# A change to a kernel

A Trainium2 kernel in raw Bass for eight cores. Each change is traced through the code before it is run; then its result is given, and at the end why.

## The inputs

From the reference program:

~~~python
D_MODEL = 1024
BATCH = 16
SEQ = 2048
DEPTH = 2
N_META = 16
POOL_WINDOWS = (2, 4, 8, 16)
POOL_GROUP = 128
POOL_WIDTH = POOL_GROUP * len(POOL_WINDOWS)
N_HEADS = 16
QK_NOPE = 64
QK_ROPE = 32
V_DIM = 64
Q_RANK = 256
KV_RANK = 128
QK_DIM = QK_NOPE + QK_ROPE
ATT_WIDTH = N_HEADS * V_DIM
SM_SCALE = QK_DIM ** -0.5
ROPE_THETA = 10000.0
Q_BLOCK = 128
D_FF = -(-8 * D_MODEL // (3 * 256)) * 256
NORM_EPS = 1e-6
MASK_VALUE = -1e30
IN_SIZES = (POOL_WIDTH, Q_RANK, KV_RANK, QK_ROPE, D_MODEL, D_MODEL)
D_IN = POOL_WIDTH + Q_RANK + KV_RANK + QK_ROPE + 2 * D_MODEL
IN_OFFSETS = (POOL_WIDTH,
              POOL_WIDTH + Q_RANK,
              POOL_WIDTH + Q_RANK + KV_RANK,
              POOL_WIDTH + Q_RANK + KV_RANK + QK_ROPE,
              POOL_WIDTH + Q_RANK + KV_RANK + QK_ROPE + D_MODEL)
kernel_name = "hybrid_pool_mla_gated_block"
def setup_inputs(seed: int = 0) -> dict:
    key = jax.random.key(seed)
    ks = jax.random.split(key, 20)
    def w(k, shape, fan_in):
        return jax.random.normal(k, shape, jnp.float32) * (fan_in ** -0.5)
    def gain(k, shape):
        return 1.0 + 0.05 * jax.random.normal(k, shape, jnp.float32)
    return {
        "x": jax.random.normal(ks[0], (BATCH, SEQ, D_MODEL), jnp.float32),
        "meta_tokens": jax.random.normal(ks[1], (N_META, D_MODEL), jnp.float32),
        "norm_mix_g": gain(ks[2], (DEPTH, D_MODEL)),
        "w_in": w(ks[3], (DEPTH, D_MODEL, D_IN), D_MODEL),
        "pool_w": w(ks[4], (DEPTH, len(POOL_WINDOWS), POOL_GROUP, POOL_GROUP), POOL_GROUP),
        "pool_scale": gain(ks[5], (DEPTH, POOL_WIDTH)),
        "q_norm_g": gain(ks[6], (DEPTH, Q_RANK)),
        "kv_norm_g": gain(ks[7], (DEPTH, KV_RANK)),
        "w_uq": w(ks[8], (DEPTH, Q_RANK, N_HEADS * QK_DIM), Q_RANK),
        "w_ukv": w(ks[9], (DEPTH, KV_RANK, N_HEADS * (QK_NOPE + V_DIM)), KV_RANK),
        "w_pa": w(ks[10], (DEPTH, POOL_WIDTH, D_MODEL), POOL_WIDTH),
        "w_pb": w(ks[11], (DEPTH, ATT_WIDTH, D_MODEL), ATT_WIDTH),
        "w_o": w(ks[12], (DEPTH, D_MODEL, D_MODEL), D_MODEL),
        "norm_ffn_g": gain(ks[13], (DEPTH, D_MODEL)),
        "w_gate": w(ks[14], (DEPTH, D_MODEL, D_FF), D_MODEL),
        "w_up": w(ks[15], (DEPTH, D_MODEL, D_FF), D_MODEL),
        "w_down": w(ks[16], (DEPTH, D_FF, D_MODEL), D_FF),
        "final_norm_g": gain(ks[17], (D_MODEL,)),
    }
~~~

## The kernel

This version passes the check below. Parts that the changes do not touch are left out, as marked.

~~~python
import collections
import numpy as np
from contextlib import ExitStack
import concourse.bass as bass
import concourse.mybir as mybir
from concourse.bass_utils import run_bass_kernel_spmd
F32 = mybir.dt.float32
BF16 = mybir.dt.bfloat16
AF = mybir.ActivationFunctionType
ALU = mybir.AluOpType
D = 1024
KC = 8
NM = 16
SEQ = 2048
L = NM + SEQ
LP = 17 * 128
NS = 2
NCORES = 8
DEPTH = 2
NH = 16
DFF = 2816
FC = DFF // 128
EPS = 1e-6
SM_SCALE = 96 ** -0.5
POOL_W = (2, 4, 8, 16)
NT_LAYER = 34
TW = 4096
KT = [(128 * i, 128) for i in range(17)]
T512 = [(0, 512), (512, 512), (1024, 512), (1536, 512), (2048, 16)]
QB = [(0, 512), (512, 512), (1024, 512), (1536, 512), (2048, 16)]
VW = 66
BLK = 344
NB = 6
NSPAN = 3
SPAN = 2 * BLK
NPT = 6
LAG = 5
SM_GMIX, SM_GFFN, SM_PSC, SM_QG, SM_KVG, SM_GFIN, SM_N = 0, 8, 16, 20, 22, 23, 31
FIRST = [(s, i) for s in range(NS) for i in range(NB)]
LAT_ENDS = 7
SPANS = [(s, l, sp) for l in range(DEPTH) for s in range(NS) for sp in range(NSPAN)]
def blocks_of(t0, n):
    return range(t0 // BLK, (min(t0 + n, L) - 1) // BLK + 1)
PASSES = [(0, (0, 1)), (0, (2, 3, 4)), (1, tuple(range(5))), (2, tuple(range(5))), (3, tuple(range(5)))]
VISITS = [(p, n, hd, qbs) for p, (n, qbs) in enumerate(PASSES) for hd in range(NH)]
# ... lines 46 to 58 left out
TILES, TILE_SPAN = attention_tiles()
def key_parts(v):
    return (0, 1) if VISITS[v][3] == (0, 1) else (0, 1, 2, 3, 4)
def value_parts(v):
    return (0,) if VISITS[v][3] == (0, 1) else (0, 1, 2)
def final_projection(v):
    return "v", v, value_parts(v)[-1]
def mm_ns(n, cols):
    return n * (cols / 2.4 + 2.5)
class Plan:
    def __init__(self):
# ... lines 70 to 72 left out
        self.tile_of = {}
        self.weights = self.weight_order()
        self.place_weights()
        self.asked = self.taken = 0
        self.dring = self.sring = self.pring = self.tring = 0
        self.pv_no = {}
        self.valued = 0
        self.turns = []
        self.turned = collections.defaultdict(list)
        self.deep = True
        self.held = {}
        self.lanes = {"z": collections.deque(), "n": collections.deque(), "p": collections.deque()}
        self.lane_order = ["z", "n", "p"]
        self.now = self.credit = 0.0
        self.rate = 0.7
        self.squares_due = []
        self.marks = {"q": "", "k": ""}
        self.lay_out()
        self.count()
    def count(self):
        self.nth, self.nth_of = {}, {}
        kinds, of = collections.Counter(), collections.Counter()
        for st in self.steps:
            kinds[st[0]] += 1
            of[st[:2]] += 1
            assert st not in self.nth, st
            self.nth[st] = kinds[st[0]]
            self.nth_of[st] = of[st[:2]]
    @staticmethod
    def weight_order():
        order = [(0, TW, ("z", 1, 0, NB - 1, 3)), (3, TW, ("u", 0, 3, 1))]
# ... lines 104 to 114 left out
    def place_weights(self):
        ends = [LAT_ENDS, -1, -1]
        self.buffer, self.before, self.turn_of = [0], [None], [1]
        holder, turns = [0, None, None], [1, 0, 0]
        for t in range(1, len(self.weights)):
            b = min(range(3), key=lambda i: ends[i])
            self.buffer.append(b)
            self.before.append(holder[b])
            turns[b] += 1 + self.mixed(t)
            self.turn_of.append(turns[b])
            holder[b] = t
            ends[b] = t
    def mixed(self, t):
        return self.weights[t][2][0] == "pb"
    def ask(self, most):
        while self.asked < min(len(self.weights), most):
            p = self.before[self.asked]
            if p is not None and self.weights[p][2] not in self.emitted:
                return
            self.emit(("w", self.buffer[self.asked], self.asked))
            self.asked += 1
    def take(self, idx, name, most=3):
        t = self.taken
        assert self.weights[t][0] == idx, (t, self.weights[t], idx)
        self.taken += 1
        self.ask(t + most)
        assert self.asked > t
        self.tile_of[name] = t
    def emit(self, step):
        assert step not in self.emitted, step
        self.emitted.add(step)
        self.steps.append(step)
    def release(self, b):
        if b in self.held:
            self.emit(self.held.pop(b))
    def group(self, *step):
        b = 5 + self.dring % (2 if self.deep else 3)
        self.dring += 1
        if step[0] != "fu":
            for x in list(self.held):
                self.release(x)
        self.release(b)
        self.in_bank(b, step)
        self.emit(step)
        return b
    def in_bank(self, b, name):
        self.uses[b] += 1
        self.use[name] = (b, self.uses[b])
    def put(self, lane, steps, mark=None, after=0.0):
        for cost, st in steps:
            self.lanes[lane].append((self.now + after, cost, st))
        if mark is not None:
            self.lanes[lane].append((self.now + after, 0.0, mark))
    def pop(self, lane):
        t, cost, st = self.lanes[lane].popleft()
        if st.__class__ is tuple:
            self.emit(st)
        elif st.__class__ is not str:
            st()
        return cost
    def passed(self, c):
        self.now += c
        self.credit += self.rate * c
        while self.credit > 0.0:
            ready = [n for n in self.lane_order if self.lanes[n] and self.lanes[n][0][0] <= self.now]
            if not ready:
                self.credit = 0.0
                return
            self.credit -= self.pop(ready[0])
    def upto(self, mark):
        for n in self.lane_order:
            if any(x[2] == mark for x in self.lanes[n]):
                while self.lanes[n][0][2] != mark:
                    self.pop(n)
                self.pop(n)
    def flush(self):
        for n in self.lane_order:
            while self.lanes[n]:
                self.pop(n)
    def weave(self, main, fill, lead=1.0):
        tot_m = sum(x[0] for x in main if x[0].__class__ is float) or 1.0
        tot_f = sum(x[0] for x in fill if x[0].__class__ is float) or 1.0
# ... lines 197 to 224 left out
        def begin():
            if v % 4 == 0 and v and v // 4 + 1 < len(VISITS) // 4:
                self.emit(("wa", (v // 4 + 1) % 2, v // 4 + 1))
            if hd < 2:
                self.emit(("kr", v))
        def v_unit(vg):
            return (8 * 29.0 if vg < 2 else 29.0, lambda: self.group("v", v, vg))
# ... lines 232 to 242 left out
    def attention(self, v0, v1, ahead, drain):
        def score(t):
            b = (0, 1, 2, 7)[self.sring % (4 if self.deep else 3)]
            self.sring += 1
            self.in_bank(b, ("score", t))
            self.emit(("score", t))
        def values(t):
            v, qb, ki, first, final = TILES[t]
            hd = VISITS[v][2]
            if first:
                self.pv_no[v, qb] = self.pring
                self.in_bank(3 + self.pring % 2, ("pv", v, qb))
                self.pring += 1
            self.emit(("values", t))
            if final:
                self.emit(("finish", v, qb))
                if hd % 2 == 1:
                    self.turns.append([6, v, qb])
        def turn(v, qb):
            r = self.tring % 2
            self.tring += 1
            self.group("turn", r, v, qb)
            self.turned[VISITS[v][1], qb].append((r, v))
        def later(t):
            while self.valued < t:
                values(self.valued)
                self.valued += 1
        def step(t):
            later(t - LAG + 1)
            if t < TILE_SPAN[v1 - 1][1]:
                score(t)
            for x in self.turns:
                x[0] -= 1
            while self.turns and self.turns[0][0] <= 0:
                turn(*self.turns.pop(0)[1:])
        def rest():
            while self.turns:
                turn(*self.turns.pop(0)[1:])
        def tile_cost(t):
            v, qb, ki, first, final = TILES[t]
            return 17 * 27.0 if ki is None else mm_ns(1, 512 - max(0, ki * 128 - QB[qb][0]))
        def value_cost(t):
            v, qb, ki, first, final = TILES[t]
            return 17 * 29.0 if ki is None else 29.0 * (4 - max(0, ki - QB[qb][0] // 128))
# ... lines 287 to 289 left out
            nxt = self.projections(v + 1) if v + 1 < v1 or ahead else []
            total = len(nxt)
            for t in range(begin, end):
                units.append((tile_cost(t) + (value_cost(t - LAG) if t >= LAG else 0.0), lambda t=t: step(t)))
                while nxt and (t - begin + 1) * (total + 1) > (total - len(nxt) + 0.5) * (end - begin):
                    units.append(nxt.pop(0))
            assert not nxt
        if drain:
            for t in range(end, end + LAG):
                units.append((value_cost(t - LAG), lambda t=t: step(t)))
            units.append((0.0, rest))
        return units
    def square(self, e, b, m):
        self.emit(("sq", b, e, m))
    def square_late(self, e, b, m):
        while self.squares_due:
            self.square(*self.squares_due.pop(0))
        if b is not None:
            self.squares_due.append((e, b, m))
    def norm(self, e, b):
        self.group("sum", e, b)
        return [(520.0, ("nrm", b, e, c)) for c in range(KC)]
    def latents(self, s, l, i, split):
        units = []
        def soon(lane_mark, steps):
            self.marks[lane_mark] = "%s%d_%d_%d" % (lane_mark, s, l, i)
            self.put("z", steps, self.marks[lane_mark], 2500.0)
        def z_unit(j):
            self.upto(self.marks["q" if j < 2 else "k"])
            self.group("z", s, l, i, j)
            if split and j in (1, 2):
                self.emit(("zsq", s, l, i, j - 1))
        def q_norm():
            if split:
                self.emit(("zsq", s, l, i, 2))
            self.group("qn", s, l, i)
            soon("q", [(590.0, ("cq", s, l, i, j)) for j in range(2)])
        def k_norm():
            self.group("kn", s, l, i)
            soon("k", [(590.0, ("ck", s, l, i)), (2100.0, ("rope", s, l, i))])
# ... lines 330 to 334 left out
    def load_x(self, m):
        s, i = FIRST[m]
        if (s, i) == (1, 0):
            self.emit(("meta", 1, "lat"))
        self.emit(("ld_m", i % 2, s, i))
    def normed_first(self, m):
        s, i = FIRST[m]
        self.emit(("st_n", i % 2, s, 0, i))
        if m + 2 < len(FIRST):
            self.load_x(m + 2)
        else:
            self.emit(("ld_h", i % 2, 0))
# ... lines 347 to 356 left out
        def squares(i):
            for m in range(KC):
                self.square(("mix", 0, i), i % 2, m)
        def sums(i):
            self.put("n", self.norm(("mix", 0, i), i % 2))
        def normed(i):
            self.flush()
            self.normed_first(i)
            if i == 0:
                do(("consts", 1))
# ... lines 367 to 390 left out
        def sums(m):
            s, i = FIRST[m]
            self.put("n", self.norm(("mix", s, i), i % 2), None, 3000.0)
            self.put("n", [(0.0, lambda: self.normed_first(m))], "h%d" % m)
        def squares(m):
            s, i = FIRST[m]
            out = []
            for c in range(KC):
                out += [(0.0, lambda c=c: self.square(("mix", s, i), i % 2, c)), ("gap", 450.0)]
            return out
        def begin(m):
            return [(mm_ns(KC, BLK), lambda: sums(m))]
# ... lines 403 to 417 left out
    def folds(self):
        def scale():
            for l in range(DEPTH):
                self.emit(("fold_w", l))
        units = [(0.0, scale)]
        for l in range(DEPTH):
            for g in range(4):
                for half in range(2):
                    units.append((mm_ns(1, 512), lambda l=l, g=g, half=half: self.group("fold", l, g, half)))
            units.append((0.0, lambda l=l: self.emit(("st_w", l))))
        return units
    def load_span(self, kind, k):
        for b in range(2):
            self.emit((kind, b, k))
    def u_units(self, k):
        s, l, sp = SPANS[k]
        def start():
            self.take(l * NT_LAYER + 3, ("u", k))
            self.emit(("halo", k))
        def unit(b, g):
            self.group("u", k, g, b)
            if b == 1:
                self.put("p", [(1650.0, ("scan", k, g))], None, 1500.0)
                self.put("p", [(1400.0, ("pool", k, g))], "p%d_%d" % (k, g))
        return [(0.0, start)] + [(mm_ns(KC, BLK), lambda b=b, g=g: unit(b, g)) for g in range(4) for b in range(2)]
# ... lines 443 to 445 left out
        def pooled():
            for g in range(4):
                self.upto("p%d_%d" % (k, g))
# ... lines 449 to 455 left out
    def wo_units(self, k):
        s, l, sp = SPANS[k]
        def start():
            for i in range(2):
                self.take(l * NT_LAYER + 12 + i, ("wo", k, i))
        def job(b, m):
            self.group("wo", k, b, m)
            self.square_late(("ffn", k, b), b, m)
            if b == 1 and m == 1:
                self.put("n", self.norm(("ffn", k, 0), 0), None, 3000.0)
        c = mm_ns(KC, BLK)
        return [(0.0, start)] + [(c * (1.5 if b else 1.0), lambda b=b, m=m: job(b, m), c) for b in range(2) for m in range(KC)]
    def ffn_units(self, k):
        s, l, sp = SPANS[k]
        at = {}
        def start(i):
            self.take(l * NT_LAYER + 14 + i, ("ffn", k, i))
        def gate_mm(c, b):
            at["bank"] = self.group("fg", k, c, b)
        def gate_out(c, b):
            self.emit(("ft", k, c, b))
            self.held[at["bank"]] = ("fp", k, c, b)
        def gate(c, b):
            gate_mm(c, b)
            gate_out(c, b)
        def up(c, b):
            x = at["bank"]
            self.group("fu", k, c, b)
            self.release(x)
            self.emit(("ff", k, c, b))
        def job(c, b):
            return [(mm_ns(KC, BLK), lambda: gate(c, b)), (mm_ns(KC, BLK), lambda: up(c, b))]
        def late():
            gate_mm(0, 0)
            self.square_late(None, None, None)
            gate_out(0, 0)
            self.put("n", self.norm(("ffn", k, 1), 1), None, 3000.0)
        out = [(0.0, lambda: (start(0), start(1), self.flush()))]
        first = []
        for b in range(2):
            for c in range(4):
                first += job(c, b)
        out += [(c * 1.5, f, c) for c, f in [(mm_ns(2 * KC, BLK), late)] + first[1:8]] + [(0.0, self.flush)] + first[8:]
        for i in range(2, FC // 2):
            out.append((0.0, lambda i=i: start(i)))
            for cc in range(2):
                for b in range(2):
                    out += job(2 * i + cc, b)
        return out
    def down_units(self, k):
        s, l, sp = SPANS[k]
        def job(b, m):
            if b == 0:
                self.take(l * NT_LAYER + 25 + m, ("dn", k, m))
            self.group("dn", k, m, b)
            self.square_late(("out", k, b), b, m)
        return [(mm_ns(FC, BLK), lambda b=b, m=m: job(b, m)) for m in range(KC) for b in range(2)]
    def turn_units(self, k):
# ... lines 514 to 516 left out
        def norm(b):
            self.square_late(None, None, None)
            self.put("n", self.norm(("out", k, b), b), None, 3000.0)
            def stores():
                if last:
                    do(("st_o", b, k))
                else:
                    do(("st_n", b, s, l + 1, 2 * sp + b))
                    do(("st_h", b, k))
                if k + 1 < len(SPANS):
                    do(("ld_h", b, k + 1))
            self.put("n", [(0.0, stores)], "n%d_%d" % (k, b))
# ... lines 529 to 533 left out
        def ready(b):
            return [(0.0, lambda: self.upto("n%d_%d" % (k, b)))]
# ... lines 536 to 540 left out
        def cost(u):
            return u[1] if u[0] == "gap" else u[0] if u[0].__class__ is float else 0.0
        tot = [sum(map(cost, z)) or 1.0 for z in (x, y)]
        at, done, out = [0, 0], [0.0, 0.0], []
# ... lines 545 to 557 left out
    def load_b(self, k):
        s, l, sp = SPANS[k]
        for b in range(2):
            for qb in self.query_blocks(2 * sp + b):
                if len(self.turned[l * NS + s, qb]) < KC:
                    return False
        self.load_span("ld_b", k)
        return True
    @staticmethod
    def query_blocks(i):
        return [qb for qb, (q0, qn) in enumerate(QB) if q0 < (i + 1) * BLK and q0 + qn > i * BLK]
# ... lines 569 to 585 left out
    def turns_out(self, k):
        return [(c * 2.5, f, c) for c, f in self.turn_units(k)]
    def tokens(self, n):
        out = [("after", lambda: self.load_b(n * NSPAN))]
        for k in range(n * NSPAN, (n + 1) * NSPAN):
            out += self.body(k) + self.turns_out(k)
        return out + [(0.0, self.flush)]
    def lay_out(self):
        self.first_alone(3)
        self.emit(("fold_ld",))
        self.ask(2)
        pre = [(0.0, lambda: self.load_span("ld_n", 0))]
        pre += self.u_units(0) + [(0.0, self.flush)]
        for c, f in self.projections(0):
            f()
        self.weave(self.attention(0, 16, True, False), self.early_latents(3, 6, True) + self.folds() + self.early_latents(6, 9, False) + pre)
        self.deep = False
        body = self.body(0, self.early_latents(9, 12, False))
        self.weave(self.attention(16, 32, True, False), body)
        fill = self.turns_out(0) + self.body(1) + self.turns_out(1) + self.body(2) + self.turns_out(2)
        self.weave(self.attention(32, 48, False, True), fill, 1.03)
        for c, f in self.projections(48):
            f()
        self.weave(self.attention(48, 64, False, True), self.tokens(1), 1.03)
        for c, f in self.projections(64):
            f()
        self.weave(self.attention(64, 80, False, True), self.tokens(2), 1.03)
        self.rate = 1.0
        self.lane_order = ["z", "p", "n"]
        self.weave([], self.tokens(3))
    def lat_norm(self, s, l, i):
        return ("mix", s, i) if l == 0 else ("out", SPANS.index((s, l - 1, i // 2)), i % 2)
    def normed(self, e, b):
        return self.nth[("nrm", b, e, KC - 1)]
class Engine:
    def __init__(self, eng):
        self.do = eng
        self.seen = {}
    def wait_ge(self, sem, value):
        if self.seen.get(sem.name, 0) < value:
            self.seen[sem.name] = value
            self.do.wait_ge(sem, value)
def masked(qb, ki):
    return ki is None or ki * 128 >= QB[qb][0]
def build_program():
    nc = bass.Bass("TRN2", target_bir_lowering=False)
    dram = lambda n, s, d, k: nc.dram_tensor(n, s, d, kind=k).ap()
# ... lines 633 to 645 left out
    P = Plan()
    use, nth, nth_of = P.use, P.nth, P.nth_of
    mask_nth = {}
    for st in P.steps:
# ... lines 650 to 656 left out
    with ExitStack() as st_:
        sbt = lambda n, s, d: st_.enter_context(nc.sbuf_tensor("sb_" + n, s, d))
        sem = lambda n: st_.enter_context(nc.semaphore(n))
        sems = lambda n, k: [sem("%s%d" % (n, i)) for i in range(k)]
        rope = sbt("rope", [128, L], F32)
        ones = sbt("ones", [128, 128], BF16)
# ... lines 663 to 667 left out
        WB = [sbt("wb%d" % i, [128, TW], BF16) for i in range(3)]
        WA = [sbt("wa%d" % i, [128, 1536], BF16) for i in range(2)]
# ... lines 670 to 677 left out
        PT = [sbt("pt%d" % i, [128, 512], BF16) for i in range(NPT)]
# ... lines 679 to 695 left out
        UW = 16 + SPAN
        U = reg[:, 32 * BLK:32 * BLK + 4 * UW].rearrange("p (g t) -> p g t", g=4)
# ... lines 698 to 701 left out
        nx = nx_t[:, :].rearrange("p (b c t) -> p b c t", b=2, c=KC)
# ... lines 703 to 710 left out
        rt_t = sbt("rt", [32, 2 * BLK], F32)
        rt = [rt_t[:, i * BLK:(i + 1) * BLK] for i in range(2)]
        PS = [st_.enter_context(nc.psum_tensor("ps%d" % i, [128, 512], F32)) for i in range(8)]
        ps_full, ps_out = sems("ps_full", 8), sems("ps_out", 8)
        w_in, wa_in = sems("w_in", 3), sems("wa_in", 2)
        h_in, hn_in, bx_in, x_in = sems("h_in", 2), sems("hn_in", 2), sems("bx_in", 2), sems("x_in", 4)
        meta_in, smalls_in, rope_in = sem("meta_in"), sem("smalls_in"), sem("rope_in")
        invc_in, ident_in, poolw_in = sem("invc_in"), sem("ident_in"), sems("poolw_in", DEPTH)
        wpa_in, fold_scaled, fold_stored = sems("wpa_in", DEPTH), sem("fold_scaled"), sems("fold_stored", DEPTH)
        n_stored, h_stored, b_stored = sems("n_stored", 2), sems("h_stored", 2), sems("b_stored", 2)
        init_done, meta_done, kr_done, rc_done = sem("init_done"), sem("meta_done"), sem("kr_done"), sem("rc_done")
        nrm_done, cq_done, ck_done = sem("nrm_done"), sem("cq_done"), sem("ck_done")
        rt_done, rope_done = sem("rt_done"), sem("rope_done")
        halo_done, scan_done, fix_done, pool_done = sem("halo_done"), sem("scan_done"), sem("fix_done"), sem("pool_done")
        merged_done = sem("merged_done")
        sq_done, zsq_done, rstd_done = sem("sq_done"), sem("zsq_done"), sem("rstd_done")
        rq_done, rk_done, ft_done = sem("rq_done"), sem("rk_done"), sem("ft_done")
        mask_done = sem("mask_done")
        block = st_.enter_context(nc.Block())
        def full(name):
            b, u = use[name]
            return ps_full[b], u
        def out(name):
            b, u = use[name]
            return ps_out[b], u
        def sm(l, col):
            return smalls[:, l * SM_N + col: l * SM_N + col + 1]
        def weights(name):
            t = P.tile_of[name]
            b = P.buffer[t]
            return WB[b], (w_in[b], 16 * P.turn_of[t])
        def attn(n):
            return n % NS, n // NS
        def on_act(st):
            p = VISITS[st[2] if st[0] == "turn" else st[1]][0]
            return p >= 2 or p == 0 and st[0] != "k"
        def block_cols(i):
            return max(i * BLK, NM), (i + 1) * BLK
        def q_done(s, l, t0, w):
            return cq_done, nth[("cq", s, l, blocks_of(t0, w)[-1], 1)]
        def kv_done(s, l, t0, w):
            return ck_done, nth[("ck", s, l, blocks_of(t0, w)[-1])]
        def h_loaded(k, b):
            return h_in[b], 16 * (5 + b + k + 1)
        def wsum_of(k):
            s, l, sp = SPANS[k]
            return 0 if l == DEPTH - 1 and (s, sp) != (0, 0) else 1
        @block.tensor
        def _(eng):
            pe = Engine(eng)
            def chain(o, pairs):
                for i, (a, c) in enumerate(pairs):
                    ins = pe.do.matmul(o, a, c, start=i == 0, stop=i == len(pairs) - 1)
                return ins
            for st in P.steps:
# ... lines 766 to 777 left out
                if kind == "q":
                    t0, w = T512[i]
                    pe.wait_ge(*q_done(s, l, t0, w))
                    chain(ps[:, :w], [(wa[:, off + c * 128:off + (c + 1) * 128], cqn[s][:, c, t0:t0 + w])
                                      for c in range(2)]).then_inc(ps_full[bank], 1)
                elif kind == "k":
                    t0, w = T512[i]
                    pe.wait_ge(*kv_done(s, l, t0, w))
                    chain(ps[:, :w], [(wa[:, off + 256:off + 384], ckvn[s][:, t0:t0 + w])]).then_inc(ps_full[bank], 1)
                elif kind == "v":
                    kts = KT[8 * i:8 * i + 8]
                    pe.wait_ge(init_done, 1)
                    pe.wait_ge(*kv_done(s, l, kts[0][0], len(kts) * 128))
                    for j, (k0, kn) in enumerate(kts):
                        ins = pe.do.matmul(ps[:kn, j * 64:(j + 1) * 64], ckvn[s][:, k0:k0 + kn], wa[:, off + 320:off + 384],
                                           start=True, stop=True)
                    ins.then_inc(ps_full[bank], 1)
                elif kind == "score":
                    v, qb, ki, first, final = TILES[st[1]]
# ... lines 797 to 807 left out
                    else:
# ... lines 809 to 812 left out
                        ins = pe.do.matmul(ps[:, :qn - c0], KhT[f][:, k0:k0 + 128], QhT[f][:, q0 + c0:q0 + qn],
                                           start=True, stop=True)
                    ins.then_inc(ps_full[bank], 1)
                elif kind == "values":
                    t = st[1]
# ... lines 818 to 841 left out
                    if final:
                        ins.then_inc(ps_full[bank], 1)
                elif kind == "turn":
                    _, r, v, qb = st
                    pe.wait_ge(*out(("pv", v, qb)))
                    pe.wait_ge(ident_in, 16)
                    if qb == 4:
                        ins = pe.do.matmul(ps[:, 0:16], bp[0:16, 16, :], ident[0:16, 0:16], start=True, stop=True)
                    else:
                        for u in range(4):
                            ins = pe.do.matmul(ps[:, u * 128:(u + 1) * 128], bp[:, qb * 4 + u, :], ident[:, :],
                                               start=True, stop=True)
                    ins.then_inc(ps_full[bank], 1)
                elif kind == "sum":
                    _, e, b = st
                    pe.wait_ge(init_done, 1)
                    pe.wait_ge(sq_done, nth[("sq", b, e, KC - 1)])
                    chain(ps[:, :BLK], [(ones[:, :], nx[:, b, m, :]) for m in range(KC)]).then_inc(ps_full[bank], 1)
                elif kind == "z":
                    _, s, l, i, j = st
                    wt, loaded = weights(("lat", s, l, i // 2))
                    wv = wt[:, :].rearrange("p (k c) -> p k c", k=KC)
                    pe.wait_ge(*loaded)
                    pe.wait_ge(nrm_done, P.normed(P.lat_norm(s, l, i), i % 2))
                    chain(ps[:, :BLK], [(wv[:, c, j * 128:(j + 1) * 128], nx[:, i % 2, c, :])
                                        for c in range(KC)]).then_inc(ps_full[bank], 1)
                elif kind == "qn":
                    _, s, l, i = st
                    if ("zsq", s, l, i, 1) in nth:
                        pe.wait_ge(zsq_done, nth[("zsq", s, l, i, 1)])
                    else:
                        pe.wait_ge(*out(("z", s, l, i, 1)))
                        pe.wait_ge(*out(("z", s, l, i, 0)))
                    chain(ps[:, :BLK], [(ones[:, :], sqq[0][:, :]), (ones[:, :], sqq[1][:, :])]).then_inc(ps_full[bank], 1)
                elif kind == "kn":
                    _, s, l, i = st
                    if ("zsq", s, l, i, 2) in nth:
                        pe.wait_ge(zsq_done, nth[("zsq", s, l, i, 2)])
                    else:
                        pe.wait_ge(*out(("z", s, l, i, 2)))
                    chain(ps[:, :BLK], [(ones[:, :], sqq[2][:, :])]).then_inc(ps_full[bank], 1)
                elif kind == "u":
                    _, k, g, b = st
# ... lines 885 to 888 left out
                    chain(ps[:, :BLK], [(wv[:, c, g * 128:(g + 1) * 128], hn[:, b, c, :])
                                        for c in range(KC)]).then_inc(ps_full[bank], 1)
                elif kind == "fold":
                    _, l, g, half = st
                    pe.wait_ge(fold_scaled, l + 1)
                    pe.wait_ge(wpa_in[l], 16)
                    chain(ps[:, :], [(poolw[:, l, g, :], wpa[l][:, g, half * 512:(half + 1) * 512])]).then_inc(ps_full[bank], 1)
                elif kind in ("ga", "gb", "pa", "pb"):
                    _, k, j, b = st
# ... lines 898 to 907 left out
                    else:
                        wv = wt[:, 2048:3072].rearrange("p (k c) -> p k c", k=8)
                        pe.wait_ge(bx_in[b], 16 * nth_of[("ld_b", b, k)])
                        ins = chain(ps[:, :BLK], [(wv[:, c, :], bx[:, b, c, :]) for c in range(8)])
                    ins.then_inc(ps_full[bank], 1)
                elif kind == "wo":
                    _, k, b, m = st
# ... lines 915 to 918 left out
                    chain(ps[:, :BLK], [(wv[:, c, m % 4 * 128:(m % 4 + 1) * 128], merged[:, c, b * BLK:(b + 1) * BLK])
                                        for c in range(KC)]).then_inc(ps_full[bank], 1)
                elif kind in ("fg", "fu"):
                    _, k, c, b = st
# ... lines 923 to 925 left out
                    pe.wait_ge(nrm_done, P.normed(("ffn", k, b), b))
                    chain(ps[:, :BLK], [(wv[:, i, :], hn[:, b, i, :]) for i in range(KC)]).then_inc(ps_full[bank], 1)
                elif kind == "dn":
                    _, k, m, b = st
                    wt, loaded = weights(("dn", k, m))
                    wv = wt[:, :FC * 128].rearrange("p (k c) -> p k c", k=FC)
                    pe.wait_ge(*loaded)
                    pe.wait_ge(*out(("fu", k, FC - 1, b)))
                    chain(ps[:, :BLK], [(wv[:, c, :], actT[:, c, b * BLK:(b + 1) * BLK])
                                        for c in range(FC)]).then_inc(ps_full[bank], 1)
        @block.scalar
        def _(eng):
            act = Engine(eng)
            stored = [0, 0]
            def fn(o, i, f, **kw):
                return act.do.activation(out=o, in_=i, func=f, **kw)
            for st in P.steps:
# ... lines 943 to 948 left out
                elif kind == "score":
                    t = st[1]
                    v, qb, ki, first, final = TILES[t]
                    cols = 272 if ki is None else QB[qb][1] - max(0, ki * 128 - QB[qb][0])
                    act.wait_ge(*full(st))
                    fn(PT[t % NPT][:, :cols], ps[:, :cols], AF.Exp, scale=SM_SCALE).then_inc(ps_out[bank], 1)
                elif kind == "k" and on_act(st):
                    _, v, i = st
                    t0, w = T512[i]
                    act.wait_ge(*full(st))
                    fn(KhT[v % 2][0:64, t0:t0 + w], ps[0:64, :w], AF.Copy).then_inc(ps_out[bank], 1)
                elif kind == "v" and on_act(st):
                    _, v, i = st
                    cnt = len(KT[8 * i:8 * i + 8])
                    act.wait_ge(*full(st))
                    fn(Vh[v % 2][:, 8 * i:8 * i + cnt, 0:64], ps[:, :cnt * 64].rearrange("p (k d) -> p k d", k=cnt),
                       AF.Copy).then_inc(ps_out[bank], 1)
                elif kind == "turn" and on_act(st):
                    _, r, v, qb = st
                    qn = QB[qb][1]
                    act.wait_ge(b_stored[r], 16 * (nth_of[st] - 1))
                    act.wait_ge(*full(st))
                    fn(bst[r][:, :qn], ps[:, :qn], AF.Copy).then_inc(ps_out[bank], 1)
                elif kind == "sq":
                    _, b, e, m = st
                    if e[0] == "ffn":
                        act.wait_ge(*out(("wo", e[1], b, m)))
                    elif e[0] == "out":
                        act.wait_ge(*out(("dn", e[1], m, b)))
                    else:
                        _, s, i = e
                        if i == 0:
                            act.wait_ge(meta_done, 4 if s == 0 else 5)
                        if (s, i) == (0, 0):
                            act.wait_ge(x_in[m // 2], 16)
                        else:
                            act.wait_ge(h_in[b], 16 * nth_of[("ld_m", b, s, i)])
                        if i >= 2:
                            act.wait_ge(*full(("z", s, 0, i - 2, 3)))
                        elif s == 1:
                            act.wait_ge(*full(("z", 0, 0, NB - 2 + i, 3)))
                    act.wait_ge(n_stored[b], 16 * stored[b])
                    fn(nx[:, b, m, :], h[:, b, m, :], AF.Square).then_inc(sq_done, 1)
                elif kind in ("sum", "qn", "kn"):
                    if kind == "sum":
                        r, n, done = rstd[st[2]], D, rstd_done
                    else:
                        r, n, done = (rq, 256, rq_done) if kind == "qn" else (rk, 128, rk_done)
                    act.wait_ge(*full(st))
                    fn(r[:, :], ps[:, :BLK], AF.Ln, scale=1.0 / n, bias=EPS).then_inc(ps_out[bank], 1)
                    act.wait_ge(*out(st))
                    fn(r[:, :], r[:, :], AF.Exp, scale=-0.5).then_inc(done, 1)
                elif kind == "z":
                    _, s, l, i, j = st
                    if j < 3 and ("zsq", s, l, i, 0) not in nth:
                        act.wait_ge(*((cq_done, nth[("cq", s, l, i, 0)] - 1) if j < 2 else (ck_done, nth[("ck", s, l, i)] - 1)))
                        act.wait_ge(*full(st))
                        fn(zb[:, j, :], ps[:, :BLK], AF.Copy)
                        fn(sqq[j][:, :], ps[:, :BLK], AF.Square).then_inc(ps_out[bank], 1)
                elif kind == "zsq":
                    _, s, l, i, j = st
                    act.wait_ge(*out(("z", s, l, i, j)))
                    fn(sqq[j][:, :], zb[:, j, :], AF.Square).then_inc(zsq_done, 1)
                elif kind == "u":
                    _, k, g, b = st
                    if k:
                        act.wait_ge(pool_done, nth[("pool", k - 1, g)])
                    act.wait_ge(*full(st))
                    lo = 16 + b * BLK
                    fn(U[:, g, lo:lo + BLK], ps[:, :BLK], AF.Copy).then_inc(ps_out[bank], 1)
                elif kind in ("ga", "gb"):
                    _, k, j, b = st
                    s, l, sp = SPANS[k]
                    if j:
                        act.wait_ge(merged_done, nth[("pb", k, j - 1, b)])
                    else:
                        if k:
                            act.wait_ge(merged_done, nth[("pb", k - 1, KC - 1, b)])
                        if b == 0 and wsum_of(k) == 1:
                            act.wait_ge(pool_done, nth[("pool", k, 3)])
                    act.wait_ge(*full(st))
                    o = 0 if kind == "ga" else BLK
                    fn(eab[b][:, o:o + BLK], ps[:, :BLK], AF.Tanh, scale=0.5).then_inc(ps_out[bank], 1)
                elif kind == "ft":
                    _, k, c, b = st
                    z = nth[("ff", k, c, b)] - 1
                    if z >= 2:
                        act.wait_ge(*out(("fu",) + ffn_order[z - 2]))
                    act.wait_ge(*full(("fg", k, c, b)))
                    fn(sg[z % 2][:, :], PS[use[("fg", k, c, b)][0]][:, :BLK], AF.Tanh, scale=0.5).then_inc(ft_done, 1)
        @block.vector
        def _(eng):
            dve = Engine(eng)
            def tt(o, a, c, op):
                return dve.do.tensor_tensor(out=o, in0=a, in1=c, op=op)
            def stt(o, a, s, c, op0, op1):
                return dve.do.scalar_tensor_tensor(out=o, in0=a, scalar=s, in1=c, op0=op0, op1=op1)
            def copy(o, a):
                return dve.do.tensor_copy(out=o, in_=a)
# ... lines 1048 to 1053 left out
            for st in P.steps:
# ... lines 1055 to 1062 left out
                elif kind == "meta":
                    _, b, k = st
                    if k == "lat":
                        dve.wait_ge(nrm_done, P.normed(("mix", 0, NB - 2), 0))
                    else:
                        dve.wait_ge(*h_loaded(k, 0))
# ... lines 1069 to 1106 left out
                    r = P.pv_no[v, qb] % 2
                    o = v % 2 * 64
                    dve.wait_ge(*full(("pv", v, qb)))
                    if qb == 4:
                        dve.do.reciprocal(out=rc[r][0:16, 0:1], in_=PS[bank][0:16, 64:65]).then_inc(rc_done, 1)
                        dve.wait_ge(rc_done, nth[st])
                        ins = dve.do.tensor_scalar(out=bp[0:16, 16, o:o + 64], in0=PS[bank][0:16, 0:64],
                                                   scalar1=rc[r][0:16, 0:1], scalar2=None, op0=ALU.mult)
                    else:
                        v = PS[bank][:, 0:260].rearrange("p (u d) -> p u d", u=4)
                        dve.do.reciprocal(out=rc[r][:, :], in_=v[:, :, 64]).then_inc(rc_done, 1)
                        dve.wait_ge(rc_done, nth[st])
                        ins = tt(bp[:, qb * 4:qb * 4 + 4, o:o + 64], v[:, :, 0:64],
                                 rc[r][:, :].unsqueeze(2).broadcast_to([128, 4, 64]), ALU.mult)
                    ins.then_inc(ps_out[bank], 1)
                elif kind == "nrm":
                    _, b, e, c = st
                    if e[0] == "mix":
                        dst, g = nx, sm(0, SM_GMIX + c)
                    elif e[0] == "ffn":
                        dst, g = hn, sm(SPANS[e[1]][1], SM_GFFN + c)
                    else:
                        l = SPANS[e[1]][1]
                        dst, g = (h, sm(l, SM_GFIN + c)) if l == DEPTH - 1 else (nx, sm(l + 1, SM_GMIX + c))
                    dve.wait_ge(smalls_in, 16)
                    dve.wait_ge(rstd_done, nth[("sum", e, b)])
                    stt(dst[:, b, c, :], h[:, b, c, :], g, rstd[b][:, :], ALU.mult, ALU.mult).then_inc(nrm_done, 1)
                elif kind == "z":
                    _, s, l, i, j = st
                    if j == 3:
                        dve.wait_ge(*full(st))
# ... lines 1138 to 1151 left out
                elif kind == "rope":
# ... lines 1153 to 1156 left out
                    tt(rt[0], zb[0:32, 3, :], rope[0:32, t0:t0 + BLK], ALU.mult)
                    tt(rt[1], zb[32:64, 3, :], rope[32:64, t0:t0 + BLK], ALU.mult).then_inc(rt_done, 1)
                    dve.wait_ge(rt_done, nth[st])
                    tt(kr[64 * s:64 * s + 32, t0:t0 + BLK], rt[0], rt[1], ALU.add)
                    tt(kr[64 * s + 32:64 * s + 64, t0:t0 + BLK], rt[0], rt[1], ALU.add).then_inc(rope_done, 1)
                elif kind == "halo":
                    k = st[1]
# ... lines 1164 to 1173 left out
                elif kind == "scan":
# ... lines 1175 to 1180 left out
                    dve.do.tensor_tensor_scan(ws, U[:, g, 16:UW], U[:, g, 16 - wnd:UW - wnd], wsl[:, g:g + 1],
                                              ALU.add, ALU.subtract).then_inc(scan_done, 1)
                elif kind == "pool":
                    _, k, g = st
# ... lines 1185 to 1187 left out
                    if SPANS[k][2] == 0:
                        dve.wait_ge(invc_in, 16)
                        tt(ws[:, 0:16], ws[:, 0:16], invc[:, g * 16:(g + 1) * 16], ALU.mult).then_inc(fix_done, 1)
                        dve.wait_ge(fix_done, 4 * (k // NSPAN) + g + 1)
                    copy(halo3[:, g, :], U[:, g, UW - 16:UW])
# ... lines 1193 to 1206 left out
                elif kind == "pa":
                    _, k, j, b = st
                    dve.wait_ge(*out(("ga", k, j, b)))
                    dve.wait_ge(*full(st))
                    stt(eab[b][:, 0:BLK], eab[b][:, 0:BLK], 1.0, ps[:, :BLK], ALU.add, ALU.mult).then_inc(ps_out[bank], 1)
                elif kind == "pb":
                    _, k, j, b = st
                    dve.wait_ge(*out(("gb", k, j, b)))
                    dve.wait_ge(*full(st))
                    stt(eab[b][:, BLK:], eab[b][:, BLK:], 1.0, ps[:, :BLK], ALU.add, ALU.mult).then_inc(ps_out[bank], 1)
                    dve.wait_ge(*out(("pa", k, j, b)))
                    dve.wait_ge(*out(st))
                    for l in range(DEPTH):
                        dve.wait_ge(fold_stored[l], 16)
                    tt(merged[:, j, b * BLK:(b + 1) * BLK], eab[b][:, 0:BLK], eab[b][:, BLK:], ALU.add).then_inc(merged_done, 1)
                elif kind == "wo":
                    _, k, b, m = st
# ... lines 1224 to 1226 left out
                    dve.wait_ge(*full(st))
                    stt(h[:, b, m, :], ps[:, :BLK], 0.5, h[:, b, m, :], ALU.mult, ALU.add).then_inc(ps_out[bank], 1)
                elif kind == "fp":
                    _, k, c, b = st
                    z = nth[("ff", k, c, b)] - 1
                    bank, turn = use[("fg", k, c, b)]
                    dve.wait_ge(ft_done, nth[("ft", k, c, b)])
                    stt(sg[z % 2][:, :], sg[z % 2][:, :], 1.0, PS[bank][:, :BLK], ALU.add, ALU.mult).then_inc(ps_out[bank], 1)
                elif kind == "ff":
                    _, k, c, b = st
# ... lines 1237 to 1293 left out
            def load_x(b, s, i):
                lo, hi = block_cols(i)
                xs = xT[s].rearrange("(c p) t -> p c t", p=128)
                return sp_.do.dma_start(out=h[:, b, :, lo - i * BLK:], in_=xs[:, :, lo - NM:hi - NM])
# ... lines 1298 to 1380 left out
def _ktile(W, cols):
    K = W.shape[0]
    kc = K // 128
    return W[:, cols].reshape(kc, 128, len(cols)).transpose(1, 0, 2).reshape(128, kc * len(cols))
# ... lines 1385 to 1420 left out
def _consts():
    inv = (1.0 / (np.float32(10000.0) ** (np.arange(0, 32, 2, dtype=np.float32) / np.float32(32)))).astype(np.float32)
    ang = (np.arange(L, dtype=np.float32)[:, None] * inv[None, :]).astype(np.float32)
    cos = np.cos(ang).astype(np.float32).T
    sin = np.sin(ang).astype(np.float32).T
    cos2 = np.concatenate([cos, cos], 0)
    sin2 = np.concatenate([-sin, sin], 0)
    rope = np.concatenate([cos2, sin2, cos2, sin2], 0).astype(np.float32)
    invc = np.zeros((128, 64), np.float32)
    for g, w in enumerate(POOL_W):
        invc[:, g * 16:(g + 1) * 16] = float(w) / np.minimum(np.arange(16) + 1.0, float(w))
    return rope, invc
_CACHE = {}
# ... lines 1434 to 1465 left out
~~~

## The check

Each version is built for the chip and then run in the instruction-level simulator with its race detector on. The run must end, and the outputs must be finite and agree with the reference within bounds. A version can fail by a data race, a semaphore race, a deadlock, NaN or inf, wrong values, a read of memory that it has not written, or a refusal by the build. The simulator fills memory that was never written with NaN and refuses most reads of bytes that still belong to an earlier tile.

## Change 1, to the kernel above

~~~diff
--- before.py
+++ after.py
@@ -85,7 +85,7 @@
         self.lane_order = ["z", "n", "p"]
         self.now = self.credit = 0.0
         self.rate = 0.7
-        self.squares_due = []
+        self.squares_due, self.adds_due = [], []
         self.marks = {"q": "", "k": ""}
         self.lay_out()
         self.count()
@@ -302,8 +302,16 @@
     def square(self, e, b, m):
         self.emit(("sq", b, e, m))
     def square_late(self, e, b, m):
+        adds, self.adds_due = self.adds_due, []
+        for st in adds:
+            self.emit(st)
+            if st[0] == "pair" and st[3] == 3:
+                self.adds_due.append(("quad",) + st[1:3])
         while self.squares_due:
-            self.square(*self.squares_due.pop(0))
+            due = self.squares_due.pop(0)
+            self.square(*due)
+            if due[2] % 2 == 1:
+                self.adds_due.append(("pair", due[1], due[0], due[2]))
         if b is not None:
             self.squares_due.append((e, b, m))
     def norm(self, e, b):
@@ -489,13 +497,20 @@
             gate_mm(0, 0)
             self.square_late(None, None, None)
             gate_out(0, 0)
+        def late_up():
+            x = at["bank"]
+            self.group("fu", k, 0, 0)
+            self.release(x)
+            self.square_late(None, None, None)
+            self.emit(("ff", k, 0, 0))
             self.put("n", self.norm(("ffn", k, 1), 1), None, 3000.0)
         out = [(0.0, lambda: (start(0), start(1), self.flush()))]
         first = []
         for b in range(2):
             for c in range(4):
                 first += job(c, b)
-        out += [(c * 1.5, f, c) for c, f in [(mm_ns(2 * KC, BLK), late)] + first[1:8]] + [(0.0, self.flush)] + first[8:]
+        lead = [(mm_ns(KC, BLK), late), (mm_ns(2 * KC, BLK), late_up)]
+        out += [(c * 1.5, f, c) for c, f in lead + first[2:8]] + [(0.0, self.flush)] + first[8:]
         for i in range(2, FC // 2):
             out.append((0.0, lambda i=i: start(i)))
             for cc in range(2):
@@ -723,6 +738,7 @@
         rt_done, rope_done = sem("rt_done"), sem("rope_done")
         halo_done, scan_done, fix_done, pool_done = sem("halo_done"), sem("scan_done"), sem("fix_done"), sem("pool_done")
         merged_done = sem("merged_done")
+        pair_done, quad_done = sem("pair_done"), sem("quad_done")
         sq_done, zsq_done, rstd_done = sem("sq_done"), sem("zsq_done"), sem("rstd_done")
         rq_done, rk_done, ft_done = sem("rq_done"), sem("rk_done"), sem("ft_done")
         mask_done = sem("mask_done")
@@ -855,8 +871,14 @@
                 elif kind == "sum":
                     _, e, b = st
                     pe.wait_ge(init_done, 1)
-                    pe.wait_ge(sq_done, nth[("sq", b, e, KC - 1)])
-                    chain(ps[:, :BLK], [(ones[:, :], nx[:, b, m, :]) for m in range(KC)]).then_inc(ps_full[bank], 1)
+                    if e[0] == "mix":
+                        pe.wait_ge(sq_done, nth[("sq", b, e, KC - 1)])
+                        parts = range(KC)
+                    else:
+                        pe.wait_ge(pair_done, nth[("pair", b, e, KC - 1)])
+                        pe.wait_ge(quad_done, nth[("quad", b, e)])
+                        parts = (0, 4, 6)
+                    chain(ps[:, :BLK], [(ones[:, :], nx[:, b, m, :]) for m in parts]).then_inc(ps_full[bank], 1)
                 elif kind == "z":
                     _, s, l, i, j = st
                     wt, loaded = weights(("lat", s, l, i // 2))
@@ -988,6 +1010,8 @@
                         elif s == 1:
                             act.wait_ge(*full(("z", 0, 0, NB - 2 + i, 3)))
                     act.wait_ge(n_stored[b], 16 * stored[b])
+                    if ("pair", b, e, 1) in nth:
+                        act.wait_ge(rstd_done, nth[("sum", e, b)] - 1)
                     fn(nx[:, b, m, :], h[:, b, m, :], AF.Square).then_inc(sq_done, 1)
                 elif kind in ("sum", "qn", "kn"):
                     if kind == "sum":
@@ -1119,6 +1143,14 @@
                         ins = tt(bp[:, qb * 4:qb * 4 + 4, o:o + 64], v[:, :, 0:64],
                                  rc[r][:, :].unsqueeze(2).broadcast_to([128, 4, 64]), ALU.mult)
                     ins.then_inc(ps_out[bank], 1)
+                elif kind == "pair":
+                    _, b, e, m = st
+                    dve.wait_ge(sq_done, nth[("sq", b, e, m)])
+                    tt(nx[:, b, m - 1, :], nx[:, b, m - 1, :], nx[:, b, m, :], ALU.add).then_inc(pair_done, 1)
+                elif kind == "quad":
+                    _, b, e = st
+                    dve.wait_ge(pair_done, nth[("pair", b, e, 3)])
+                    tt(nx[:, b, 0, :], nx[:, b, 0, :], nx[:, b, 2, :], ALU.add).then_inc(quad_done, 1)
                 elif kind == "nrm":
                     _, b, e, c = st
                     if e[0] == "mix":
~~~

### Trace

1. Hunks, in order.
 - `Plan.__init__`: adds the list `adds_due`.
 - `square_late`: emits the adds that are due. A `pair` with m = 3 queues a `quad`. An emitted square with odd m queues `("pair", b, e, m)`.
 - `ffn_units`: new `late_up`. The norm of ("ffn", k, 1) moves from `late` into it; `lead` replaces the first two units.
 - Semaphores `pair_done` and `quad_done` are added.
 - PE `sum`: for "ffn" and "out" it waits on those two and multiplies over `nx[:, b, m]` for m in (0, 4, 6); for "mix" it is unchanged.
 - ACT `sq`: where pairs exist, a wait on `rstd_done` for `nth[("sum", e, b)] - 1`.
 - DVE: `pair` adds `nx[m]` into `nx[m-1]`; `quad` adds `nx[2]` into `nx[0]`.

2. Is every pair emitted before its sum? `wo_units` runs b = 0 with m = 0..7, then b = 1, calling `square_late(("ffn", k, b), b, m)` each time. Number the calls 0 to 15.
 - Call 0 pushes (b0, 0). Call 1 emits `sq` m0. Call 2 emits `sq` m1 and queues pair 1. Call 3 emits pair 1 and `sq` m2.
 - Call 4 emits `sq` m3 and queues pair 3. Call 5 emits pair 3, queues the quad and emits `sq` m4. Call 6 emits the quad and `sq` m5. Call 7 emits pair 5 and `sq` m6.
 - Call 8 emits `sq` b0 m7 and queues pair 7. Call 9 emits pair 7, then `sq` b1 m0, and returns. Only then does `if b == 1 and m == 1` run `self.norm(("ffn", k, 0), 0)`, which emits the sum.
 So all four pairs and the quad of b0 precede the b0 sum, and no `nth` lookup misses.

3. The b1 side: call 15 leaves (b1, 7) due. `late` calls `square_late(None, None, None)`, which emits `sq` b1 m7 and queues pair 7. `late_up` calls it again, which emits pair 7, and then calls `norm`. The order is complete here too.

4. Down: calls alternate b, with number 2m + b. Square (m7, b0) is call 14's push, emitted at call 15, so its pair is queued then. `norm(0)` in `turn_units` calls `square_late(None, None, None)`, emitting pair (b0, 7) and `sq` (b1, 7) and queuing pair (b1, 7). The call in `norm(1)` emits that pair. The callers of `norm(b)` lie in left-out lines, so their spacing cannot be read; calls with b = 0 and then b = 1 would suit.

5. Is the sum right arithmetically? After the pairs, `nx[0]` = 0+1, `nx[2]` = 2+3, `nx[4]` = 4+5, `nx[6]` = 6+7. The quad makes `nx[0]` = 0+1+2+3. Chunks 0, 4 and 6 therefore hold all eight squares once. The extra rounding is one or two additions stored back to `nx`, whose dtype is in a left-out line; that is small for a mean over 1024 values.

6. Operands: `tensor_tensor` on `nx` tiles of 128 partitions with both inputs starting at partition 0. The Trainium skill's VectorE page describes a hang when two SBUF inputs start in different quadrants; these do not. Output and first input are the same range, element for element, without shift.

7. Read after write: the pair waits `sq_done` for `nth[("sq", b, e, m)]`; the squares of m-1 and m are both counted by that value, since ACT issues them in plan order and the queue is strict FIFO. The quad waits `pair_done` for pair 3, which counts pair 1 before it. PE waits on pair 7 and the quad. Each read has a semaphore.

8. Next suspicion: can the new wait in `sq` be met from where it stands? The line is `act.wait_ge(rstd_done, nth[("sum", e, b)] - 1)`, placed before the Square. Who increments `rstd_done`? In the ACT branch for "sum", `fn(r[:, :], r[:, :], AF.Exp, scale=-0.5).then_inc(done, 1)` with `done = rstd_done`. That is ACT itself, once per sum, in plan order; the DVE line `dve.wait_ge(rstd_done, nth[("sum", e, b)])` uses the same count of one per sum.

9. Take k = 0 and e = ("ffn", 0, 1), b = 1. Let N = `nth[("sum", ("ffn", 0, 0), 0)]`. The b1 sum is emitted later, in `late_up`, so its number is at least N + 1, more if mix sums fall between. The wait value for the squares of ("ffn", 0, 1) is thus at least N.

10. Where is the first of those squares in the plan? By step 2, `sq` b1 m0 is emitted inside `square_late` of call 9, and sum number N is emitted just after it by `norm`, in the same `job`. ACT walks `for st in P.steps` in order, so it meets `sq` b1 m0 first and blocks until `rstd_done` ≥ N.

11. Is the condition true there? `("pair", 1, ("ffn", 0, 1), 1)` is in `nth`, since pair 1 of b1 is emitted at call 11. Could `Engine.seen` skip the wait? It skips only if ACT had already waited for N or more. Earlier squares with pairs are those of ("ffn", 0, 0), whose value is N - 1. So the wait is issued.

12. At that moment `rstd_done` can be at most N - 1, because increment N is made by the Exp of sum N, behind the blocked instruction in ACT's own stream. Other engines cannot supply it: the printed lines give it no other producer, and a second one would break the DVE count. PE can finish the sum N matmul, but its Ln and Exp wait behind the square. ACT never goes on. The Trainium skill's PSUM page says the ScalarE queue is strict FIFO, so the later Exp cannot pass ahead.

13. Does the same happen in `down_units`? The square (m0, b1) is emitted at call 2, while sum ("out", k, 0) comes from `norm(0)` after all down calls; the value for ("out", k, 1) is at least that sum's number. The same self-wait appears, but it is later in the program than the ffn one.

14. What of write-after-read on `nx`? For b = 0 the value N - 1 names only sums already emitted, so it is satisfiable and orders the previous sum's PE reads and DVE adds. No race has to be considered for b = 1, as the program stops.

15. Weighing: the pair and quad order, the arithmetic and the operands hold. The wait in `sq` for b = 1 asks ACT for an increment that ACT itself makes later, on every schedule, already in the first span's `wo` phase. The left-out lines of `weave` only interleave units and cannot move a sum ahead of a square emitted in the same `job`. Forecast: a deadlock with ACT stuck and PE, DVE and the DMA queues waiting behind it.

Verdict before the run: it deadlocks (chance of passing: 3 in 100).

### Result

The version deadlocked.

~~~text
DeadlockException: Deadlock detected!
simulate(): machine quiescent with 5 timeline(s) still parked — deadlock:
  Core 0: ACT waits for an instruction of its own.
  Core 0: ACT is stuck at I-47228 (EventSemaphore, just before kernel.py:963): rstd_done (Sem167) is 12 and must be >= 13. ACT I-47233 (Activation, kernel.py:963) would add 1, but comes 5 instructions after this wait, on the same engine; 47 more instructions would add to it.
  Core 0: PL is stuck at I-66900 (EventSemaphore, just before kernel.py:1321): ps_out1 (Sem109) is 103 and must be >= 105. ACT I-47237 (Activation, kernel.py:963) would add 1, but comes 9 instructions after I-47228, where ACT is stuck; 755 more instructions would add to it.
  Core 0: PE is stuck at I-4374 (EventSemaphore, just before kernel.py:829): ps_out0 (Sem108) is 103 and must be >= 104. ACT I-47235 (Activation, kernel.py:963) would add 1, but comes 7 instructions after I-47228, where ACT is stuck; 755 more instructions would add to it.
  Core 0: SP is stuck at I-69663 (EventSemaphore, just before kernel.py:1409): ps_out7 (Sem115) is 104 and must be >= 108. ACT I-47793 (Activation, kernel.py:963) would add 1, but comes 565 instructions after I-47228, where ACT is stuck; 1067 more instructions would add to it.
  Core 0: DVE is stuck at I-57908 (EventSemaphore, just before kernel.py:1069): ps_full6 (Sem106) is 152 and must be >= 153. PE I-4384 (Matmult, kernel.py:779) would add 1, but comes 10 instructions after I-4374, where PE is stuck; 1067 more instructions would add to it.
~~~

## Trying a fix

Steps 8 to 12 found it: ACT I-47228 is that `rstd_done` wait, N being 13, with 12 reached and I-47233 behind it. Sums alternate buffers, so minus one is no per-buffer predecessor. The existing `wo` and `dn` waits already order reuse of `nx`; the added wait goes.

~~~diff
--- before.py
+++ after.py
@@ -1011,6 +1011,4 @@
                             act.wait_ge(*full(("z", 0, 0, NB - 2 + i, 3)))
                     act.wait_ge(n_stored[b], 16 * stored[b])
-                    if ("pair", b, e, 1) in nth:
-                        act.wait_ge(rstd_done, nth[("sum", e, b)] - 1)
                     fn(nx[:, b, m, :], h[:, b, m, :], AF.Square).then_inc(sq_done, 1)
                 elif kind in ("sum", "qn", "kn"):
~~~

No square then waits for a later Exp, for "ffn" or "out". Old adds stay ordered before new squares: the previous sum waits on `pair_done` and `quad_done`, the later `wo` or `dn` matmul follows it on PE, DVE waits for that bank, and ACT waits for DVE's `ps_out`. Remaining risks are the left-out placement of `norm(b)`, which likely runs b = 0 then 1, and rounding of the added squares. Both look small. Chance of passing: 88 in 100.

The patched version passed the check.

The run confirms that the deadlock is gone and that no race or wrong value appears; the patched version was not run on a chip. The patch cures the fault and gives up only the added wait: pairs, quads and the three-chunk sum stay. For the `norm(b)` callers the forecast guessed at left-out lines. The two deleted lines also served the "out" squares, so no other printed place needs mending.

## Why change 1 failed

The rule is that an engine meets its own stream in order, so a wait for a count that can be reached only through an increment by a later instruction of that same engine is never met. On ACT the order is that of the plan walk `for st in P.steps`.

Before the change a square waited on `out(("wo", e[1], b, m))` or `out(("dn", e[1], m, b))`, both raised by DVE.

A chip would hang too: the Trainium skill's PSUM page calls the ScalarE queue strict FIFO.

The trace in hindsight. The forecast was right. Step 10 decided it, and steps 8 and 12 add that ACT alone raises `rstd_done`. The counts agree with step 9: "47 more" plus I-47233 makes the 48 sums of 12 spans, due after the 12 mix sums. Step 4 rested on left-out callers of `norm(b)` and step 5 on an unseen dtype; the patched version keeps both, and in the simulator its plan built and its values agreed. Step 13's second self-wait, at the "out" squares of b = 1, came from the same line; no run reached it, and it is gone in the patched version.

To carry over. When a wait is added to one engine's stream, find which engine raises that semaphore; if it is the same engine, check in the emitted order that the awaited increment comes before the wait for every block, here b = 1 as well as b = 0.
